# A change to a kernel

A Trainium2 kernel in Tile. Each change is traced through the code before it is run; then its result is given, and at the end why.

## The inputs

From the reference program:

~~~python
D_MODEL = 1024
BATCH = 1
SEQ = 256
DEPTH = 1
N_MEM = 256
EPS = 1e-6
FOX_HEADS = 8
FOX_HEAD_DIM = 64
FOX_WIDTH = FOX_HEADS * FOX_HEAD_DIM
Q_BLOCK = 128
GDN_HEADS = 4
GDN_HEAD_DIM = 128
GDN_WIDTH = GDN_HEADS * GDN_HEAD_DIM
CONV_WIDTH = 4
CHUNK = 64
MIX_WIDTH = FOX_WIDTH + GDN_WIDTH
IN_PROJ_SIZES = (FOX_WIDTH, FOX_WIDTH, FOX_WIDTH, FOX_HEADS,
                 GDN_WIDTH, GDN_WIDTH, GDN_WIDTH, GDN_WIDTH, GDN_HEADS, GDN_HEADS)
IN_PROJ_WIDTH = sum(IN_PROJ_SIZES)
SPLIT_POINTS = tuple(np.cumsum(IN_PROJ_SIZES)[:-1].tolist())
MEM_HEADS = 4
MEM_HEAD_DIM = D_MODEL // MEM_HEADS
D_FF = 2816
FFN_RESIDUAL_WEIGHT = 0.5
CONV_WIDTH_2 = D_MODEL
CONV_TAPS = 31
DIFF_HEADS = 8
DIFF_HEAD_DIM = 64
DIFF_V_DIM = 2 * DIFF_HEAD_DIM
QK_WIDTH = DIFF_HEADS * 2 * DIFF_HEAD_DIM
ATTN_WIDTH = DIFF_HEADS * DIFF_V_DIM
ROPE_THETA = 500000.0
ROPE_DIM = DIFF_HEAD_DIM // 4
IN_SIZES = (CONV_WIDTH_2, CONV_WIDTH_2, QK_WIDTH, QK_WIDTH, ATTN_WIDTH, D_MODEL, D_MODEL)
def setup_inputs(seed=0):
    out = dict(first_inputs(seed))
    for name, value in second_inputs(seed + 1).items():
        if name != "x":
            out[name + "_2"] = value
    return out
def setup_inputs(seed=0):
    import zlib
    import numpy as np
    out = dict(_drawn_inputs(seed))
    spreads = {}
    factors = {'ffn1_post_norm': 3.338,
     'gdn_out_norm': 3.304,
     'mix_post_norm': 2.901,
     'mem_pre_norm': 3.858,
     'mem_kv_norm': 2.733,
     'mem_post_norm': 3.343,
     'ffn2_pre_norm': 4.346,
     'ffn2_post_norm': 6.842,
     'norm1_g_2': 6.874,
     'conv_dw_b_2': 64.0,
     'conv_ln_g_2': 43.695,
     'conv_ln_b_2': 64.0,
     'b_pw2_2': 64.0,
     'q_norm_g_2': 8.0,
     'k_norm_g_2': 8.0,
     'lambda_q1_2': 64.0,
     'lambda_k1_2': 64.0,
     'lambda_q2_2': 8.0,
     'lambda_k2_2': 8.0,
     'subln_g_2': 39.775,
     'norm2_g_2': 6.784,
     'router_bias_2': 8.0}
    for name, (base, spread) in spreads.items():
        noise = np.random.default_rng([zlib.crc32(name.encode()), seed]).standard_normal(out[name].shape)
        drawn = base * np.exp(spread * noise) if base else spread * noise
        out[name] = __import__('jax').numpy.asarray(drawn.astype(out[name].dtype))
    for name, factor in factors.items():
        out[name] = (out[name] * factor).astype(out[name].dtype)
    return out
~~~

## The kernel

This version passes the check below. Parts that the changes do not touch are left out, as marked.

~~~python
import math
from contextlib import ExitStack
import concourse.bass as bass
from concourse import mybir
dt = mybir.dt
F32, F32R, I32 = dt.float32, dt.float32r, dt.int32
AF = mybir.ActivationFunctionType
ALU = mybir.AluOpType
AX = mybir.AxisListType
PSUM = bass.MemoryType.PSUM
P = 128
T = 256
D = 1024
# ... lines 14 to 26 stand in the diff
POOL_CONV, CONV_RATE = (3,), (5, 1)
W2 = 9
LAMBDA_INIT = 0.8 - 0.6 * math.exp(0.0)
# ... lines 30 to 36 stand in the diff
    import numpy as np
    c = np.zeros((P, CW), np.float32)
    def put(name, v):
        o, w = COFF[name]
        c[: v.shape[0], o : o + w] = v
    r, q = np.arange(P)[:, None], np.arange(P)[None, :]
    tri = r <= q
    same = r // 64 == q // 64
    put("ident", r == q)
    put("tri", tri)
    put("triblk", tri & same)
    put("blk1", same)
    c64, c32 = np.arange(64)[None], np.arange(32)[None]
    put("i64", r % 64 == c64)
    put("gmask", np.where(r % 64 <= c64, 0.0, NEG))
    a = r % 32
    put("lvl", np.concatenate(
        [(a // (2 * s) == c32 // (2 * s)) & (a % (2 * s) < s) & (c32 % (2 * s) >= s) for s in (1, 2, 4, 8, 16)], 1))
    put("i32", a == c32)
    put("self", a == np.arange(8)[None])
    diag = np.where(r >= q, 0.0, NEG)
    put("fmask", np.concatenate([diag, 0 * diag, diag], 1))
    put("tris", r < q)
    put("iota1", np.broadcast_to(q + 1, (P, P)))
    i8, j8 = np.arange(64) // 8, np.arange(64) % 8
# ... lines 62 to 67 stand in the diff
    return c
def _freqs():
    import numpy as np
    return np.power(500000.0, -np.arange(0, 16, 2) / 16.0).astype(np.float32)[None]
class Net:
    def __init__(self, tc, A, es):
        self.tc, self.nc, self.A, self.es = tc, tc.nc, A, es
        pool = lambda name, bufs, **k: es.enter_context(tc.tile_pool(name=name, bufs=bufs, **k))
        self.cst = pool("cst", 1)
        self.wraw = pool("wraw", NRAW)
# ... lines 78 to 80 left out
        self.ps = pool("ps", 8, space=PSUM)
# ... lines 82 to 90 left out
        self.h = self.cst.tile([P, 2, D], F32, name="h")
        self.now, self.todo, self.second = 0, [], []
        self.steady = {}
        self.wi, self.wx, self.xp, self.half, self.xi = 0, None, None, None, 0
    def low(self, n):
        return self.tc.high_priority(offset=-n)
    def c(self, name):
        o, w = COFF[name]
        return self.C[:, o - self.C0 : o - self.C0 + w]
    def load_consts(self, pool, first, last):
        self.C0 = COFF[first][0]
        n = sum(COFF[last]) - self.C0
        self.C = pool.tile([P, n], F32, name="C")
        self.nc.sync.dma_start(self.C, self.A["consts"][:, self.C0 : self.C0 + n])
    def psum(self, name="ps"):
        return self.ps.tile([P, 512], F32, name=name, tag="ps")
    def rstd(self, ss, n, mean, out=None, mul=1.0):
        nc = self.nc
        w = ss.shape[-1]
# ... lines 110 to 119 left out
    def split(self, hi, lo, src, eng=None):
        self.nc.scalar.copy(hi, src)
        (eng or self.nc.vector).tensor_sub(lo, src, hi.bitcast(F32))
# ... lines 123 to 131 left out
    def xT(self, tag="xT", bufs=1, kc=8):
# ... lines 133 to 153 left out
    def xtmp(self):
        if self.xp is None:
            x = self.act.tile([P, 2, 512], F32, name="xn", tag="xn", bufs=3)
            self.xp = x[:, 1]
            return x[:, 0]
        x, self.xp = self.xp, None
        return x
    def norm_T(self, src, gain, pre=None, out=None):
        nc = self.nc
        gB = self.gain(gain, D ** 0.5)
        hi, lo = out or self.xT()
        for t in range(2):
# ... lines 166 to 169 left out
            xn = [self.xtmp() for b in range(2)]
# ... lines 171 to 194 left out
    def post_norm(self, fps, gain, mul):
        nc = self.nc
        gB = self.gain(gain, mul * D ** 0.5)
# ... lines 198 to 207 left out
    def gran(self, ap, eng=None):
        nc = self.nc
        kc, n = ap.shape[0] // P, ap.shape[1]
        raw = self.raw([P, kc, n])
        nc.sync.dma_start(raw, ap.rearrange("(c p) n -> p c n", p=P))
        return self.wsplit(raw, eng)
    def raw(self, shape):
        self.wi += 1
        if self.wx is not None:
            tag = MOE_RAW[self.wi % len(MOE_RAW)]
            if tag == "wx":
                return self.wx.tile(shape, F32, name="wx", tag="wx", bufs=WX)
            if tag in ("gB", "xn"):
                return self.act.tile(shape, F32, name="wx", tag=tag, bufs=3)
            if tag == "xT":
                if self.half is None:
                    self.xi = 1 - self.xi
                    x = self.act.tile([P, 2, 1024], F32, name="wx", tag="xTl" if self.xi else "xTh", bufs=1)
                    self.half = x[:, 1]
                    x = x[:, 0]
                else:
                    x, self.half = self.half, None
                return x.rearrange("p (c n) -> p c n", c=shape[1])
        return self.wraw.tile(shape, F32, name="wraw", tag="wraw")
    def wsplit(self, raw, eng=None):
        kc, n = raw.shape[1:]
        out = []
        st = min(kc, max(1, 1024 // n))
        for c in range(0, kc, st):
            hi = self.whi.tile([P, st, n], F32R, name="whi", tag="whi")
            lo = self.wlo.tile([P, st, n], F32R, name="wlo", tag="wlo")
            self.split(hi, lo, raw[:, c : c + st], eng)
            out += [(hi[:, i], lo[:, i]) for i in range(st)]
        return out
# ... lines 242 to 264 left out
    def later(self, n):
        for _ in range(n):
# ... lines 267 to 271 left out
    def drain(self):
        for _, gens in self.steady.values():
            self.steps(gens, -1)
        self.steady = {}
        while self.todo:
            self.now = min(n for n, _ in self.todo)
# ... lines 278 to 281 left out
    def mm3(self, o, x, w, start, stop):
        nc = self.nc
        nc.tensor.matmul(o, x[0], w[0], start=start, stop=False)
        nc.tensor.matmul(o, x[0], w[1], start=False, stop=False)
        return nc.tensor.matmul(o, x[1], w[0], start=False, stop=stop)
    def lin_tok(self, xT, W, c0, n, ps, tmaj=False, eng=()):
        nc = self.nc
        K = W.shape[0] // P
        kc = min(K, 1024 // n)
        ws = []
        for k0 in range(0, K, kc):
            ws.append(list(enumerate(self.gran(W[k0 * P : (k0 + kc) * P, c0 : c0 + n], nc.gpsimd if k0 // kc in eng else None), k0)))
            def go(t, w):
                for k, hl in w:
                    x = [v[:, k, t * P : (t + 1) * P] for v in xT]
                    mm = self.mm3(ps[t][:, :n], x, hl, k == 0, k == K - 1)
                return mm
            if not tmaj:
                for t in range(2):
                    mm = go(t, ws[-1])
                self.tick(mm)
        if tmaj:
            for t in range(2):
                for w in ws:
                    mm = go(t, w)
# ... lines 307 to 322 stand in the diff
                    self.tick(mm)
            return mm
# ... lines 325 to 331 stand in the diff
                    self.mid(mm)
            k += len(w)
        return ps
    def bias_rows(self, vec):
        nc = self.nc
        raw = self.act.tile([33, D], F32, name="brow", tag="gB", bufs=3)
        tmp = self.act.tile([33, D], F32R, name="btmp", tag="gB", bufs=3)
        w = self.mp.tile([33, D], F32R, name="bw")
        nc.sync.dma_start(raw[0:1], vec)
        nc.sync.dma_start(raw[32:33], vec)
        nc.gpsimd.memset(w.bitcast(F32), 0.0)
        nc.scalar.copy(w[0:1], raw[0:1])
        nc.scalar.copy(tmp[32:33], raw[32:33])
        nc.vector.tensor_sub(w[32:33], raw[32:33], tmp[32:33].bitcast(F32))
# ... lines 346 to 350 left out
    def ffn(self, n, pre=None):
        nc, A = self.nc, self.A
        xT = self.norm_T(self.h, A[n + "_pre_norm"], pre)
        wg, wu, wd = A[n + "_w_gate"][0], A[n + "_w_up"][0], A[n + "_w_down"][0]
        with self.tc.tile_pool(name="ffn", bufs=1) as pool:
            hh = pool.tile([P, DFF // P, T], F32R, name="hh")
            hl = pool.tile([P, DFF // P, T], F32R, name="hl")
            def glu(g, u, c0, w):
                k = slice(c0 // P, (c0 + w) // P)
                for t in range(2):
# ... lines 361 to 363 left out
                    self.at(2, lambda s=s, t=t: self.transpose_split(s, hh[:, k], hl[:, k], t))
            for c0 in range(0, DFF, 512):
                w = min(512, DFF - c0)
                g = [self.psum("g") for _ in range(2)]
                u = [self.psum("u") for _ in range(2)]
                self.lin_tok(xT, wg, c0, w, g, c0 == 0)
                self.lin_tok(xT, wu, c0, w, u)
                glu(g, u, c0, w)
            f = self.lin_wide((hh, hl), wd)
# ... lines 373 to 390 stand in the diff
        if at is None:
            r = self.act.tile([n, P], F32, name="rowsT", tag="rowsT", bufs=2)
        else:
            r = self.mp.tile([n, P], F32, name="rowsT", tag=tag, bufs={"ds": 3, "daT": 2}[tag])
        nc.sync.dma_start(r, rows)
        o = dst if dst is not None else self.mp.tile([P, n], F32, name=name)
# ... lines 397 to 400 left out
        if at is None:
# ... lines 402 to 406 left out
        return self.mp.tile([P, 4, T], dtype, name=name, tag="b4", bufs=9)
    def w2(self, name, shape=None):
        return self.mp.tile(shape or [P, 8, 64], F32, name=name, tag="w2", bufs=W2)
    def w1(self, name):
        return self.mp.tile([P, 8, 32], F32, name=name, tag="w1", bufs=8)
    def small(self, name, *shape):
        return self.mp.tile([P, *shape], F32, name=name)
    def mixer(self, pre, host):
        nc, A, tc = self.nc, self.A, self.tc
        W = A["w_in"][0]
        with tc.tile_pool(name="mix", bufs=1) as mp:
            self.mp = mp
            fv = self.b4("fvv").rearrange("p a b -> p (a b)").rearrange("p (t d) -> p t d", t=2)
            self.w2("first"), self.w1("first1")
            self.load_consts(mp, "tri", "fmask")
# ... lines 422 to 427 left out
            ps = [self.psum("fv") for _ in range(2)]
# ... lines 429 to 464 left out
    def gate_consts(self, W):
        nc, A, mp = self.nc, self.A, self.mp
# ... lines 467 to 472 left out
        bias = self.small("gbias", 16)
# ... lines 474 to 486 left out
    def gates(self, xT, gw, st):
        nc, mp = self.nc, self.mp
        xh, xl = xT
        wh, wl, bias, coef, sgn = gw
        ps = self.psum("gt")
# ... lines 492 to 501 left out
        nF, sel = mp.tile([104, T], F32R, name="nF"), mp.tile([104, 8], F32R, name="self")
# ... lines 503 to 612 left out
        ps = self.psum(name)
# ... lines 614 to 625 left out
    def gdn_k(self, st):
# ... lines 627 to 632 left out
        th = lambda v: v.rearrange("p a b -> p (a b)").rearrange("p (t h d) -> p t h d", t=2, h=4)
# ... lines 634 to 704 left out
    def inverse_setup(self, st):
# ... lines 706 to 711 left out
        mm = []
# ... lines 713 to 718 left out
        nc.vector.tensor_sub(TT, self.c("i32").unsqueeze(1).broadcast_to([P, 8, 32]), mm[0])
# ... lines 720 to 727 left out
        ps = self.psum(name)
# ... lines 729 to 743 left out
        ps = self.psum("z")
# ... lines 745 to 758 left out
        ps = self.psum("z")
# ... lines 760 to 766 left out
    def gdn_uw(self, st):
# ... lines 768 to 777 left out
        U = self.b4("u").rearrange("p a b -> p (a b)").rearrange("p (t h d) -> p t h d", t=2, h=4)
# ... lines 779 to 787 left out
    def scan_a(self, st, n):
        nc, S = self.nc, st["S"]
# ... lines 790 to 794 left out
        ps = self.psum("ws")
# ... lines 796 to 804 left out
    def scan_b(self, st, n):
        nc, S, vn = self.nc, st["S"], st["vn"]
# ... lines 807 to 843 left out
    def fox_head(self, h, n, qk, v, g, mT):
        nc, mp = self.nc, self.mp
        q, k = qk
        fmask = self.c("fmask")
# ... lines 848 to 860 left out
                nc.tensor.matmul(pS[:, a:e], g["sel"][b : b + 40, h : h + 1].broadcast_to([40, P]),
                                 g["nF"][b : b + 40, :w],
                                 start=False, stop=True)
# ... lines 864 to 905 left out
    def mem_kv(self, mp):
        nc, A = self.nc, self.A
        W = A["mem_w_kv"][0]
# ... lines 909 to 918 left out
        for c0 in range(0, D, 512):
# ... lines 920 to 923 left out
        for c0 in range(0, D, 512):
# ... lines 925 to 930 left out
        nc, A, tc = self.nc, self.A, self.tc
# ... lines 932 to 964 left out
            p = mp.tile([P, 2, T], F32, name="mp", tag="mp", bufs=3)
# ... lines 966 to 998 left out
        nc, A = self.nc, self.A
# ... lines 1000 to 1004 left out
    def ada_load(self, i, k, pool):
        ws = []
# ... lines 1007 to 1012 left out
    def ada_round(self, i, k, ws, ps):
        nc = self.nc
        for j in range(2):
            for b in range(2):
                q = 64 * j + 32 * b
                mm = nc.tensor.matmul(ps[q : q + 1, :], self.cc[:, k + j : k + j + 1],
# ... lines 1019 to 1021 left out
        nc, A = self.nc, self.A
# ... lines 1023 to 1036 left out
    def ada_jobs(self, rows, every):
        st = {}
        def round(i, k, nxt):
            if k == 0:
                st["ps"] = self.psum("ada")
            ws = st.pop("w") if "w" in st else self.ada_load(i, k, self.mp)
# ... lines 1043 to 1052 left out
    def mod_gain(self, gain, i):
        nc = self.nc
        gB, sB = self.bcast(gain), self.mod_row(i)
# ... lines 1056 to 1058 left out
    def norm_mod_T(self, gain, i, pre):
        nc = self.nc
        gB = self.mod_gain(gain, i + 1)
        hB = self.mod_row(i)
        hi, lo = self.xT()
        for t in range(2):
# ... lines 1065 to 1068 left out
            for b in range(2):
                s = slice(b * 512, b * 512 + 512)
                xn = self.xtmp()
# ... lines 1072 to 1075 left out
    def block(self, pre):
        nc, A, tc = self.nc, self.A, self.tc
        W = A["w_in_2"][0]
# ... lines 1079 to 1114 left out
    def gate(self, xT, W, s, c0, mul=None):
# ... lines 1116 to 1134 left out
        A = self.A
# ... lines 1136 to 1173 left out
    def conv_norm(self, y, n):
        nc, mp = self.nc, self.mp
# ... lines 1176 to 1190 left out
        def mean():
            for _, gens in self.steady.values():
                self.steps(gens, -1)
            out.append(mp.tile([P, 8, T], F32, name="csq", tag="cu", bufs=1))
# ... lines 1195 to 1204 left out
        def norm():
            pr = spread(rs, "rsB")
            out.append(mp.tile([P, 8, T], F32R, name="cyh", tag="cu", bufs=1))
            out.append(mp.tile([P, 8, T], F32R, name="cyl", tag="dqT"))
            hi, lo = out
            for c in (0, 4):
                o = slice(c, c + 4)
                nc.vector.tensor_mul(y[:, o], y[:, o], pr)
                for i in range(c, c + 4):
                    nc.scalar.activation(y[:, i], y[:, i], AF.Silu, scale=self.lng[:, i : i + 1],
                                         bias=self.lnb[:, i : i + 1])
# ... lines 1216 to 1220 left out
        nc, A, mp = self.nc, self.A, self.mp
# ... lines 1222 to 1245 left out
    def lambdas(self):
        nc, A, mp = self.nc, self.A, self.mp
# ... lines 1248 to 1266 left out
        for g, mul in (("q_norm_g_2", 1.0), ("k_norm_g_2", 8.0)):
            gB = mp.tile([P, 64], F32, name=g)
# ... lines 1269 to 1272 left out
    def diff_v(self, xT, W, v, b, tmaj=False):
        ps = [self.psum("dv") for _ in range(2)]
# ... lines 1275 to 1278 left out
        nc, mp = self.nc, self.mp
        cs, sn = self.rope
        ps = [self.psum("dq") for _ in range(2)]
# ... lines 1282 to 1310 left out
    def attn_steps(self, hg, dT, v, sg):
        nc, mp = self.nc, self.mp
# ... lines 1313 to 1349 left out
        def out(h):
# ... lines 1351 to 1362 left out
            y = self.xtmp().rearrange("p (t h d) -> p t h d", t=2, h=2)
# ... lines 1364 to 1369 left out
            nc.vector.tensor_reduce(ss, jk, AX.X, ALU.add)
# ... lines 1371 to 1377 left out
            self.at(2 * j, lambda h=h0 + j: scores(h))
            self.at(2 * j + 3, lambda h=h0 + j: trans(h))
            self.at(2 * j + 4, lambda h=h0 + j: out(h))
    def moe(self, pre):
# ... lines 1382 to 1399 stand in the diff
                upd(t)
            self.wx = None
            self.overflow(h2t, U, gB)
    def logits(self, t, xf, wr, lg):
        nc = self.nc
        for k in range(8):
            mm = nc.tensor.matmul(lg[:, t], xf[:, k, t * P : (t + 1) * P], wr[0][:, k], start=k == 0, stop=k == 7)
        return mm
    def moe_norm(self, pre, each):
        nc, A, mp = self.nc, self.A, self.mp
        th = mp.tile([P, 2, D], F32R, name="h2h")
        tl = mp.tile([P, 2, D], F32R, name="h2l")
        xf = mp.tile([P, 8, T], F32, name="xf", tag="xeh", bufs=LB)
        gB = self.mod_gain(A["norm2_g_2"], 4)
        hB = self.mod_row(3)
        hi, lo = self.xT()
        xs = []
        for t in range(2):
            if pre is not None:
                pre(t)
            x = self.halves(self.h, t)
            xn = [self.xtmp() for _ in range(2)]
            xs.append(xn)
            for b, eng in enumerate((nc.vector, nc.gpsimd)):
                eng.tensor_mul(xn[b], x[b], gB[:, b * 512 : b * 512 + 512])
            rs = self.sumsq(x)
            tp = []
            for b in (1, 0):
                v = nc.vector.scalar_tensor_tensor(xn[b], xn[b], rs, hB[:, b * 512 : b * 512 + 512], ALU.mult, ALU.add)
            for b in (1, 0):
                pt = self.psum("tp")
                for c in range(4):
                    nc.tensor.transpose(pt[:, c * P : (c + 1) * P], xn[b][:, c * P : (c + 1) * P], self.ident)
                o = slice(4 * b, 4 * b + 4), slice(t * P, (t + 1) * P)
                tp.append((o, pt.rearrange("p (c t) -> p c t", c=4)))
                a = nc.scalar.copy(xf[:, o[0], o[1]], tp[-1][1])
# ... lines 1436 to 1446 stand in the diff
        w = mp.tile([P, 8, 64], F32, name="wr", tag="GT", bufs=3)
        nc.sync.dma_start(w, A["w_router_2"][0].rearrange("(c p) n -> p c n", p=P))
        bB = mp.tile([P, 64], F32, name="rbB")
        nc.sync.dma_start(bB, A["router_bias_2"].broadcast_to([P, 64]))
        return w, bB
    def route(self, lg, wr):
        nc, mp = self.nc, self.mp
        bB = wr[1]
        E = 64
        tris, ones, jrow = self.c("tris"), self.ones, self.c("iota1")
        mk = lambda n, w=64: mp.tile([P, 2, w], F32, name=n)
        col = lambda n, w=1: mp.tile([E, w], F32, name=n)
        sc, ch, sel, gates = mk("scores"), mk("choice"), mk("sel"), mk("gates")
        c, n, rem, n128 = col("cnt"), col("nSLQ", 3), col("rem"), col("n128")
        hS, nL, hQ = n[:, 0:1], n[:, 1:2], n[:, 2:3]
        ix, ix1 = col("ix", 6), col("ix1", 3)
        Sel, Off = col("Sel", NSUB), col("Off", NSUB)
# ... lines 1464 to 1471 stand in the diff
        for t in range(2):
            for g in range(8):
                nc.vector.max(m8[:, t, g], ch[:, t, 8 * g : 8 * g + 8])
        gs = mk("gs", 8)
# ... lines 1476 to 1482 left out
        low = self.c("low8").rearrange("p (i j) -> p i j", i=8).unsqueeze(1).broadcast_to([P, 2, 8, 8])
        nc.vector.tensor_mul(c2, c2, low)
        nc.vector.tensor_add(c1, c1, c2)
        gm = mk("gm", 8)
        nc.vector.tensor_reduce(gm, c1, AX.X, ALU.add)
# ... lines 1488 to 1496 left out
            nc.vector.max(v8[:, t], ch[:, t])
            nc.vector.match_replace(mr[:, t], v8[:, t], ch[:, t], 2.0 * NEG)
        nc.vector.tensor_tensor(sel, mr, ch, ALU.is_lt)
        def counts():
# ... lines 1501 to 1507 stand in the diff
            nc.vector.tensor_scalar(hS, rem, 32.5, None, ALU.is_gt)
            nc.vector.scalar_tensor_tensor(hQ, rem, 0.5, hS, ALU.is_gt, ALU.subtract)
        def index():
            pi = self.psum("idx")
            nc.tensor.matmul(pi[:E, 0:3], tris[:E, :E], n, start=True, stop=True)
            nc.tensor.matmul(pi[:E, 3:6], ones[:E, :E], n, start=True, stop=True)
            nc.vector.tensor_scalar(ix1, pi[:E, 0:3], 1.0, None, ALU.add)
            d, g = col("ud", NL), col("ug", NL)
            nc.vector.tensor_scalar(d, jrow[:E, :NL], ix1[:, 1:2], None, ALU.subtract)
            nc.vector.tensor_scalar(g, d, nL, None, ALU.is_lt)
            o1, o2, o3 = slice(0, 4 * NL), slice(4 * NL, 4 * NL + 2 * NS), slice(Q0, Q0 + NQ)
            grp = lambda a, k: a.rearrange("e (u i) -> e u i", i=k)
            wide = lambda a, k: a.unsqueeze(2).broadcast_to([E, a.shape[1], k])
            nc.vector.scalar_tensor_tensor(grp(Sel[:, o1], 4), wide(d, 4), -0.5, wide(g, 4), ALU.is_gt, ALU.mult)
            nc.vector.tensor_scalar(grp(Sel[:, o2], 2), wide(jrow[:E, :NS], 2), ix1[:, 0:1], hS,
# ... lines 1523 to 1533 stand in the diff
            pid = self.psum("ids")
            nc.tensor.matmul(pid[:1, :NSUB], self.c("ecol")[:E], Sel, start=True, stop=True)
            nc.vector.tensor_copy(ids, pid[:1, :NSUB])
        def places():
            den = mp.tile([P, 2], F32, name="den")
            nc.vector.tensor_mul(gates, sel, sc)
            nc.vector.tensor_reduce(den, gates, AX.X, ALU.add)
# ... lines 1541 to 1544 left out
            nc.tensor.matmul(pp[:E, 0:P], sel[:, 0], tris, start=True, stop=True)
            nc.tensor.matmul(pp[:E, P:T], sel[:, 0], ones, start=True, stop=False)
            nc.tensor.matmul(pp[:E, P:T], sel[:, 1], tris, start=False, stop=True)
            for t in range(2):
                nc.tensor.transpose(pg[:E, t * P : (t + 1) * P], sel[:, t], self.ident)
                nc.tensor.transpose(pg[:E, T + t * P : T + (t + 1) * P], gates[:, t], self.ident)
            nc.scalar.copy(pmT, pg[:E, :T])
            nc.scalar.copy(gT, pg[:E, T:])
            nc.vector.scalar_tensor_tensor(pmT, pp[:E, :T], 1.0, pmT, ALU.add, ALU.mult)
        def columns():
            U["Pu"], U["gU"] = self.unit_cols(pmT, gT, Sel, Off, "s")
# ... lines 1556 to 1573 stand in the diff
        ns, n = 4 * nb, 128 * nb
        G = mp.tile([P, 2, 256], F32R, name="G", tag="G", bufs=2)[:, :, :n]
        nc.vector.tensor_tensor(
            G.rearrange("p t (u s) -> p t u s", s=32),
            self.c("iota1")[:, 0:32].unsqueeze(1).unsqueeze(1).broadcast_to([P, 2, ns, 32]),
            Pu[:, :, u0 : u0 + ns].unsqueeze(3).broadcast_to([P, 2, ns, 32]), ALU.is_equal)
        if L:
            xe = [mp.tile([P, 8, 256], F32R, name="xe" + i, tag="xe" + i, bufs=LB)[:, :, :n] for i in "hl"]
        else:
            xe = [mp.tile([P, 8, P], F32, name="xe", tag="xe", bufs=2)]
        for c in range(0, 8, 2):
            ps = self.psum("gx")
            for i in range(2):
                f = slice((c + i) * P, (c + i + 1) * P)
                j = 0
                for t in range(2):
                    for h in (th, tl):
# ... lines 1591 to 1593 left out
            if L:
                self.split(xe[0][:, c : c + 2], xe[1][:, c : c + 2], pv)
# ... lines 1596 to 1600 left out
        for b in range(nb):
            for t in range(2):
                nc.tensor.matmul(pg[:, 8 * b : 8 * b + 8], G[:, t, b * P : (b + 1) * P],
                                 gU[:, t, u0 + 4 * b : u0 + 4 * b + 4].rearrange("p u i -> p (u i)"),
# ... lines 1605 to 1607 left out
        nc.vector.tensor_mul(gm[:, :nb], pg[:, : 8 * nb].rearrange("p (b u i) -> p b u i", b=nb, u=4),
                             self.c("sel4").unsqueeze(1).unsqueeze(3).broadcast_to([P, nb, 4, 2]))
        nc.vector.tensor_reduce(gs[:, :nb], gm[:, :nb].rearrange("p b u i -> p b (u i)"), AX.X, ALU.add)
        pt = self.psum("GT")
        for b in range(nb):
            for t in range(2):
                nc.tensor.transpose(pt[:, b * T + t * P : b * T + (t + 1) * P],
                                    G[:, t, b * P : (b + 1) * P].bitcast(F32), self.ident)
# ... lines 1616 to 1625 stand in the diff
                W, o = (A["w_exp_gu_2"], 2 * i) if i < 4 else (A["w_exp_down_2"], i - 4)
                src = W[0][bass.ds(e, 1)].rearrange("o (c p) n -> p (o c) n", p=P)
                nc.sync.dma_start(w, src[:, o : o + w.shape[1]])
                out[j].append(w)
        return out
    def glu(self, ps, gate, r, ahead):
        nc, mp = self.nc, self.mp
        s = mp.tile([P, 256], F32, name="es", tag="es", bufs=3)
        nc.scalar.activation(s[:r], ps[:r, :256], AF.Silu)
        nc.vector.scalar_tensor_tensor(s[:r], s[:r], gate[:r], ps[:r, 256:], ALU.mult, ALU.mult)
        ahead()
        pt = self.psum("ehT")
        for c in range(2):
            nc.tensor.transpose(pt[:, c * r : (c + 1) * r], s[:r, c * P : (c + 1) * P], self.ident[:r, :r])
        return pt[:, : 2 * r].rearrange("p (c s) -> p c s", c=2)
    def ysplit(self, y, r=P):
        yh = self.mp.tile([P, 512], F32R, name="yh", tag="yh", bufs=2)
# ... lines 1643 to 1654 stand in the diff
        xh, xl = xe
        ps = self.psum("eg")
        for k in range(0, 8, 2):
            for i, (hi, lo) in enumerate(self.wsplit(w[k // 2])):
                c = k + i
                nc.tensor.matmul(ps, xh[:, c], hi, start=c == 0, stop=False)
                nc.tensor.matmul(ps, xh[:, c], lo, start=False, stop=False)
                nc.tensor.matmul(ps, xl[:, c], hi, start=False, stop=c == 7)
        pt = self.glu(ps, gate, P, ahead)
        hh = mp.tile([P, 2, P], F32R, name="ehh", tag="ehh", bufs=2)
        hl = mp.tile([P, 2, P], F32R, name="ehl", tag="ehl", bufs=2)
        self.split(hh, hl, pt)
        wd = self.wsplit(w[4]) + self.wsplit(w[5])
        for b in range(2):
            y = self.psum("y")
            o = slice(b * 512, b * 512 + 512)
            for c, (hi, lo) in enumerate(wd):
                nc.tensor.matmul(y, hh[:, c], hi[:, o], start=c == 0, stop=False)
                nc.tensor.matmul(y, hh[:, c], lo[:, o], start=False, stop=False)
                nc.tensor.matmul(y, hl[:, c], hi[:, o], start=False, stop=c == 1)
            put(b, y)
    def unit_cols(self, pmT, gT, Sel, Off, tag):
        nc, mp = self.nc, self.mp
        E, n = Sel.shape
        nOff = mp.tile([E, n], F32, name="nOff" + tag)
        nc.vector.tensor_scalar(nOff, Off, -1.0, None, ALU.mult)
        pu = self.psum("Pu")
        pg = self.psum("gU")
        for t in range(2):
            s = slice(t * P, (t + 1) * P)
            o = slice(t * n, (t + 1) * n)
            nc.tensor.matmul(pu[:, o], pmT[:, s], Sel, start=True, stop=False)
            nc.tensor.matmul(pu[:, o], self.ones[:E], nOff, start=False, stop=True)
            nc.tensor.matmul(pg[:, o], gT[:, s], Sel, start=True, stop=True)
# ... lines 1689 to 1692 left out
        self.split(gU[:, :, :, 0], gU[:, :, :, 1], pv)
        return Pu, gU
    def unit_multi(self, ws, n, xe, gate, put, ahead):
        nc, mp = self.nc, self.mp
        r = n * len(ws)
        ps = self.psum("eg")
        for k in range(8):
            for i, w in enumerate(ws):
                o = slice(n * i, n * i + n)
                nc.tensor.matmul(ps[o], xe[:, k, o], w[k // 2][:, k % 2], start=k == 0, stop=k == 7)
        pt = self.glu(ps, gate, r, ahead)
        hT = mp.tile([P, 2, P], F32, name="ehT", tag="ehT", bufs=2)
        nc.scalar.copy(hT[:, :, :r], pt)
        for b in range(2):
            y = self.psum("y")
            for c in range(2):
                for i, w in enumerate(ws):
                    o = slice(n * i, n * i + n)
# ... lines 1711 to 1725 stand in the diff
                return
            kind, i = seq[q]
# ... lines 1728 to 1752 stand in the diff
        n, ix = U["n"], U["ix"]
        col = lambda nm, w=1: mp.tile([E, w], F32, name="ov" + nm)
        cnt, nx, xs, ok, nxi = col("c"), col("n", 4), col("x", 4), col("k", 4), mp.tile([1, 1], I32, name="ovi")
        nc.vector.memset(cnt, 0.0)
        for i, cap in enumerate((NS, NL, NQ)):
# ... lines 1758 to 1760 left out
        nc.vector.tensor_scalar(xs[:, 0:1], ix[:, 0:1], -float(NS), nx[:, 1:2], ALU.add, ALU.add)
        nc.vector.tensor_scalar(xs[:, 2:3], ix[:, 2:3], -float(NQ), nx[:, 3:4], ALU.add, ALU.add)
        for i in range(2):
            o = slice(2 * i + 1, 2 * i + 2)
            nc.vector.tensor_scalar(xs[:, o], ix[:, 1:2], i - float(NL), None, ALU.add)
            nc.vector.tensor_scalar(ok[:, o], n[:, 1:2], i + 0.5, None, ALU.is_gt)
        nc.vector.tensor_scalar(ok[:, 0:1], ix[:, 0:1], NS - 0.5, n[:, 0:1], ALU.is_gt, ALU.mult)
        nc.vector.tensor_scalar(ok[:, 2:3], ix[:, 2:3], NQ - 0.5, n[:, 2:3], ALU.is_gt, ALU.mult)
        total = nc.values_load(nxi[0:1, 0:1], min_val=0, max_val=96)
        with tc.For_i(0, total):
            hit, sel, off = col("h", 4), col("s", 4), col("o", 4)
            nc.vector.scalar_tensor_tensor(hit, xs, cnt, ok, ALU.is_equal, ALU.mult)
            nc.vector.tensor_reduce(sel[:, 0:1], hit, AX.X, ALU.add)
            nc.vector.tensor_copy(sel[:, 1:4], sel[:, 0:1].broadcast_to([E, 3]))
# ... lines 1775 to 1780 stand in the diff
            nc.tensor.matmul(pid[:1, :1], self.c("ecol")[:E], sel[:, 0:1], start=True, stop=True)
            ids = mp.tile([1, 1], I32, name="oid")
# ... lines 1783 to 1789 stand in the diff
                    ps = self.psum("ov")
                    g = GT[:, 0, t * P : (t + 1) * P]
                    nc.tensor.matmul(ps, g, yh, start=True, stop=False)
                    nc.tensor.matmul(ps, g, yl, start=False, stop=True)
                    s = slice(b * 512, b * 512 + 512)
                    v = self.xtmp()
                    nc.vector.tensor_mul(v, ps, gB[:, s])
                    nc.vector.tensor_add(self.h[:, t, s], self.h[:, t, s], v)
            self.unit_L(w, [x[:, :, :P] for x in xe], gs[:, 0:1], put, lambda: None)
            nc.vector.tensor_scalar(cnt, cnt, 1.0, None, ALU.add)
    def store(self, pre):
        o = self.A["out"][0].rearrange("(t p) d -> p t d", p=P)
        for t in range(2):
            if pre is not None:
                pre(t)
            self.nc.sync.dma_start(o[:, t], self.h[:, t])
def _net(tc, A, stages):
    with ExitStack() as es:
        net = Net(tc, A, es)
# ... lines 1809 to 1848 left out
    arrays, A = {}, {}
# ... lines 1850 to 1852 left out
        A[name] = nc.dram_tensor("in_" + name, a.shape, dt.from_np(a.dtype), kind="ExternalInput").ap()
    for name, a in (("consts", _consts()), ("freqs", _freqs())):
        arrays["in_" + name] = a
        A[name] = nc.dram_tensor("in_" + name, a.shape, F32, kind="ExternalInput").ap()
# ... lines 1857 to 1861 left out
~~~

## The check

Each version is built for the chip and then run in the instruction-level simulator with its race detector on. The run must end, and the outputs must be finite and agree with the reference within bounds. A version can fail by a data race, a semaphore race, a deadlock, NaN or inf, wrong values, a read of memory that it has not written, or a refusal by the build. The simulator fills memory that was never written with NaN and refuses most reads of bytes that still belong to an earlier tile. Tile gives a tile its slot at its first write; tiles of one tag take their slots in the order in which the code first writes them, while other ready work may be reordered; a deadlock over slots is found when the kernel is built. The race detector takes semaphore waits and drains, with what follows from them, as order. Queue order serves between TensorE's matmuls and transposes, except in the row-tile case below; on another engine it does not order a compute instruction's write after an earlier compute instruction's read, whatever the distance. It also counts as data races, when nothing orders them, two engines on one PSUM bank and 32-partition quadrant, reads included; two matmuls from different row tiles of one tiling mode into one bank and quadrant; and two Pool instructions in which different Q7 cores both read or both write the same 16 partitions, the cores being counted from each operand's start partition. A wait on an engine's compute instruction covers its earlier compute instructions. Most reads of SBUF or PSUM bytes last written under another tensor's name are refused, padding included.

## Change 1, to the kernel above

~~~diff
--- before.py
+++ after.py
@@ -14,13 +14,14 @@
 EPS = 1e-6
 DFF = 2816
 NEG = -1e30
-NL, NS, NQ = 14, 10, 29
+NL, NS, NQ, NX = 14, 10, 27, 2
 Q0 = 4 * NL + 2 * (NS + NS % 2)
-NSUB = Q0 + 4 * ((NQ + 3) // 4)
+X0 = Q0 + 4 * ((NQ + 3) // 4)
+NSUB = X0 + 2 * NX
 NRAW, WX, LB, LAST = 4, 6, 1, 4
 SHARED_POOL = (1, 2, 3)
 SEQL = (0.16, 0.7, 0.4)
-MOE_RAW = ["wx"] * WX + ["gB"] * 3 + ["xn"] * 3 + ["xT"] * 4 + ["wraw"] * NRAW
+MOE_RAW = ["wx"] * WX + ["gB"] * 3 + ["xn"] * 3 + ["wraw"] * NRAW + ["xT"] * 4
 ROUTE = (2, 3, 5, 5, 6)
 AHEAD = 0
 GATE_POOL = (0, 2)
@@ -30,7 +31,8 @@
 TWO_PI = (6.28125, 0.0019350051879882812, 3.0199159819567533e-07)
 COFF, CW = {}, 0
 for _n, _w in (("ident", P), ("tri", P), ("triblk", P), ("blk1", P), ("i64", 64), ("gmask", 64), ("lvl", 5 * 32),
-               ("i32", 32), ("self", 8), ("fmask", 3 * P), ("tris", P), ("iota1", P), ("low8", 64), ("ecol", 1), ("sel4", 4), ("sub", NSUB)):
+               ("i32", 32), ("self", 8), ("fmask", 3 * P), ("tris", P), ("iota1", P), ("low8", 64), ("ecol", 1), ("sel4", 4), ("base", 1), ("xsel", 2 * NX), ("xoff", 2 * NX),
+               ("sub", NSUB)):
     COFF[_n] = (CW, _w)
     CW += _w
 def _consts():
@@ -62,6 +64,10 @@
     put("low8", np.broadcast_to(j8 < i8, (P, 64)))
     put("ecol", np.arange(P)[:, None])
     put("sel4", r // 32 == np.arange(4)[None])
+    put("base", 64 * (r < NX))
+    x = r == np.arange(2 * NX) // 2
+    put("xsel", x)
+    put("xoff", x * (np.arange(2 * NX) % 2 * 32))
     i = np.arange(NSUB)
     i = np.where(i < 4 * NL, i % 4, np.where(i < Q0, (i - 4 * NL) % 2, 0))
     put("sub", np.broadcast_to(32 * i, (P, NSUB)))
@@ -307,16 +313,23 @@
                 if t == 0:
                     self.mid(mm)
             self.tick(mm)
-    def lin_wide(self, xT, W, last=True, eng=None, first=False, bias=None):
-        nc = self.nc
-        K = W.shape[0] // P
-        ps = [[self.psum("lw") for _ in range(2)] for _ in range(2)]
+    def lin_wide_raw(self, W):
+        raw = []
+        for k in range(0, W.shape[0], P):
+            raw.append(self.raw([P, 1, D]))
+            self.nc.sync.dma_start(raw[-1][:, 0], W[k : k + P, :])
+        return raw
+    def lin_wide(self, xT, W, last=True, first=False, bias=None, raw=None, ps=None):
+        nc = self.nc
+        K = W.shape[0] // P if raw is None else len(raw)
+        new = ps is None
+        ps = ps or [[self.psum("lw") for _ in range(2)] for _ in range(2)]
         halves = [slice(b * 512, b * 512 + 512) for b in range(2)]
         def go(t, ws, n):
             for i, (k, hl) in enumerate(ws):
                 x = [v[:, k, t * P : (t + 1) * P] for v in xT]
                 for b, o in enumerate(halves):
-                    mm = self.mm3(ps[t][b], x, [v[:, o] for v in hl], k == 0, last and k == K - 1)
+                    mm = self.mm3(ps[t][b], x, [v[:, o] for v in hl], new and k == 0, last and k == K - 1)
                     if k == 0 and bias is not None:
                         mm = nc.tensor.matmul(ps[t][b], bias[0], bias[1][:, o], start=False, stop=False)
                 if n and i % n == n - 1:
@@ -325,7 +338,10 @@
         k = 0
         while k < K:
             n = LAST if k == 0 and first or k == K - LAST else 1
-            w = [(k + i, self.gran(W[(k + i) * P : (k + i + 1) * P, :], eng)[0]) for i in range(min(n, K - k))]
+            if raw is None:
+                w = [(k + i, self.gran(W[(k + i) * P : (k + i + 1) * P, :])[0]) for i in range(min(n, K - k))]
+            else:
+                w = [(k, self.wsplit(raw[k], nc.gpsimd)[0])]
             for t in range(2):
                 mm = go(t, w, 2 if n > 1 else t)
                 if k == t == 0:
@@ -373,18 +389,28 @@
             return self.post_norm(f, A[n + "_post_norm"], 0.5)
     def psum_feat(self, name="pf"):
         return [self.psum(name)[:, :T] for _ in range(4)]
-    def lin_feat(self, xT, W, c0, ps, eng=(), fine=False):
+    def lin_feat_raw(self, W, c0=0):
+        raw = []
+        for k0 in range(0, W.shape[0], 2 * P):
+            raw.append(self.raw([P, 2, 512]))
+            self.nc.sync.dma_start(raw[-1], W[k0 : k0 + 2 * P, c0 : c0 + 512].rearrange("(c p) n -> p c n", p=P))
+        return raw
+    def lin_feat(self, xT, W, c0, ps, raw=None, eng=()):
         nc = self.nc
         xh, xl = xT
         K = W.shape[0] // P
         for k0 in range(0, K, 2):
-            for k, w in enumerate(self.gran(W[k0 * P : (k0 + 2) * P, c0 : c0 + 512], nc.gpsimd if k0 // 2 in eng else None), k0):
+            if raw is None:
+                ws = self.gran(W[k0 * P : (k0 + 2) * P, c0 : c0 + 512])
+            else:
+                ws = self.wsplit(raw[k0 // 2], nc.gpsimd if k0 // 2 in eng else None)
+            for k, w in enumerate(ws, k0):
                 for m in range(4):
                     hi, lo = [v[:, m * P : (m + 1) * P] for v in w]
                     nc.tensor.matmul(ps[m], hi, xh[:, k], start=k == 0, stop=False)
                     nc.tensor.matmul(ps[m], hi, xl[:, k], start=False, stop=False)
                     mm = nc.tensor.matmul(ps[m], lo, xh[:, k], start=False, stop=k == K - 1)
-                if fine or k % 2:
+                if raw is not None or k % 2:
                     self.tick(mm)
     def cols(self, rows, n, name="cols", dst=None, at=None, tag="ds"):
         nc = self.nc
@@ -1382,18 +1408,23 @@
         nc, A, tc = self.nc, self.A, self.tc
         with tc.tile_pool(name="moe", bufs=1) as mp:
             self.mp = mp
-            self.wx, self.wi = mp, -1
             wr = self.router_weights()
             self.load_consts(mp, "tris", "sub")
             lg = self.psum("lg")[:, : 2 * 64].rearrange("p (t e) -> p t e", t=2)
+            shared = self.lin_feat_raw(A["w_sh_gu_2"][0])
             h2T, h2t, last = self.moe_norm(pre, lambda t, xf: self.logits(t, xf, wr, lg))
+            self.wi, self.wx = -1, mp
+            fixed = self.expert_weights(range(NX))
+            self.wx = None
             U = self.route(lg, wr)
             with ExitStack() as es:
                 for i in last:
                     es.enter_context(tc.issue_after(i.ins))
-                acc = self.shared(h2T)
+                hh = self.shared(h2T, shared)
+                down = self.lin_wide_raw(A["w_sh_down_2"][0])
             self.drain()
-            self.experts(h2t, U, acc)
+            self.wx = mp
+            acc = self.experts(h2t, U, fixed, lambda acc: self.lin_wide(hh, None, last=False, raw=down, ps=acc))
             gB = self.mod_row(5)
             upd = self.add_gated(acc, gB)
             for t in range(2):
@@ -1436,11 +1467,10 @@
             mm = each(t, xf)
             for o, pt in tp:
                 self.split(hi[:, o[0], o[1]], lo[:, o[0], o[1]], pt)
-        with self.low(600):
-            for t in range(2):
-                for b in range(2):
-                    s = slice(b * 512, b * 512 + 512)
-                    self.split(th[:, t, s], tl[:, t, s], xs[t][b], nc.gpsimd)
+        for t in range(2):
+            for b in range(2):
+                s = slice(b * 512, b * 512 + 512)
+                self.split(th[:, t, s], tl[:, t, s], xs[t][b], nc.gpsimd)
         return (hi, lo), (th, tl), (mm, a, v)
     def router_weights(self):
         nc, A, mp = self.nc, self.A, self.mp
@@ -1464,8 +1494,10 @@
         ids = mp.tile([1, NSUB], I32, name="ids")
         pmT, gT = mp.tile([E, T], F32, name="pmT"), mp.tile([E, T], F32, name="gT")
         U = dict(ids=ids, pmT=pmT, gT=gT, n=n, ix=ix)
-        nc.gpsimd.memset(Sel, 0.0)
-        nc.gpsimd.memset(Off, 0.0)
+        base = self.c("base")[:E]
+        for a, k in ((Sel, "xsel"), (Off, "xoff")):
+            nc.gpsimd.memset(a[:, :X0], 0.0)
+            nc.gpsimd.tensor_copy(a[:, X0:], self.c(k)[:E])
         nc.scalar.activation(sc, lg, AF.Sigmoid)
         nc.vector.tensor_add(ch, sc, bB.unsqueeze(1).broadcast_to([P, 2, 64]))
         m8 = mp.tile([P, 2, 8, 8], F32, name="m8")
@@ -1501,7 +1533,7 @@
             pc = self.psum("cnt")
             for t in range(2):
                 nc.tensor.matmul(pc[:E, 0:1], sel[:, t], ones[:, 0:1], start=t == 0, stop=t == 1)
-            nc.vector.tensor_copy(c, pc[:E, 0:1])
+            nc.vector.tensor_scalar(c, pc[:E, 0:1], base, 0.0, ALU.subtract, ALU.max)
             nc.vector.tensor_scalar(nL, c, 192.5, None, ALU.is_gt)
             nc.vector.scalar_tensor_tensor(nL, c, 64.5, nL, ALU.is_gt, ALU.add)
             nc.vector.scalar_tensor_tensor(rem, nL, -128.0, c, ALU.mult, ALU.add)
@@ -1523,11 +1555,11 @@
                                     ALU.is_equal, ALU.mult)
             nc.vector.tensor_scalar(Sel[:, o3], jrow[:E, :NQ], ix1[:, 2:3], hQ, ALU.is_equal, ALU.mult)
             sub = self.c("sub")[:E]
-            nc.vector.tensor_scalar(n128, nL, 128.0, None, ALU.mult)
+            nc.vector.tensor_scalar(n128, nL, 128.0, base, ALU.mult, ALU.add)
             nc.vector.scalar_tensor_tensor(grp(Off[:, o1], 4), wide(d, 4), 128.0, grp(sub[:, o1], 4),
                                            ALU.mult, ALU.add)
-            nc.vector.tensor_mul(Off[:, o1], Off[:, o1], Sel[:, o1])
-            o = slice(4 * NL, NSUB)
+            nc.vector.scalar_tensor_tensor(Off[:, o1], Off[:, o1], base, Sel[:, o1], ALU.add, ALU.mult)
+            o = slice(4 * NL, X0)
             nc.vector.scalar_tensor_tensor(Off[:, o], sub[:, o], n128, Sel[:, o], ALU.add, ALU.mult)
             nc.vector.tensor_copy(ix, pi[:E, 0:6])
         def experts():
@@ -1556,18 +1588,18 @@
         for i, f in zip(ROUTE, (counts, index, experts, places, columns)):
             self.at(i, f)
         return U
-    def shared(self, h2T):
+    def shared(self, h2T, raw):
         nc, A, mp = self.nc, self.A, self.mp
         ps = self.psum_feat("sh")
-        self.lin_feat(h2T, A["w_sh_gu_2"][0], 0, ps, SHARED_POOL, True)
+        self.lin_feat(h2T, A["w_sh_gu_2"][0], 0, ps, raw, SHARED_POOL)
         hh = mp.tile([P, 2, T], F32R, name="shh", tag="yh", bufs=2)
         hl = mp.tile([P, 2, T], F32R, name="shl", tag="yl", bufs=2)
         for m in range(2):
-            s = self.xtmp()[:, :T]
+            s = mp.tile([P, 256], F32, name="es", tag="es", bufs=3)
             nc.scalar.activation(s, ps[m], AF.Silu)
             nc.vector.tensor_mul(s, s, ps[m + 2])
             self.split(hh[:, m], hl[:, m], s)
-        return self.lin_wide((hh, hl), A["w_sh_down_2"][0], last=False, eng=nc.gpsimd)
+        return hh, hl
     def slots(self, h2t, Pu, gU, u0, nb, L):
         nc, mp = self.nc, self.mp
         th, tl = h2t
@@ -1616,10 +1648,11 @@
         GT = mp.tile([P, 2, T], F32R, name="GT", tag="GT", bufs=3)
         nc.scalar.copy(GT[:, :nb], pt[:, : nb * T].rearrange("p (b t) -> p b t", b=nb))
         return xe, GT, gs
-    def expert_weights(self, ids, us):
-        nc, A, mp = self.nc, self.A, self.mp
-        es = [nc.sync.value_load(ids[0:1, u : u + 1], min_val=0, max_val=63) for u in us]
-        out = [[] for _ in us]
+    def expert_ids(self, ids, us):
+        return [self.nc.sync.value_load(ids[0:1, u : u + 1], min_val=0, max_val=63) for u in us]
+    def expert_weights(self, es):
+        nc, A = self.nc, self.A
+        out = [[] for _ in es]
         for i in range(6):
             for j, e in enumerate(es):
                 w = self.raw([P, 2, 512] if i < 4 else [P, 1, D])
@@ -1643,12 +1676,12 @@
         yl = self.mp.tile([P, 512], F32R, name="yl", tag="yl", bufs=2)
         self.split(yh[:r], yl[:r], y[:r])
         return yh[:r], yl[:r]
-    def scatter(self, y, b, GT, acc, last, r=P):
+    def scatter(self, y, b, GT, acc, last, r=P, first=False):
         nc = self.nc
         yh, yl = self.ysplit(y, r)
         for t in range(2):
             g = GT[:r, t * P : (t + 1) * P]
-            nc.tensor.matmul(acc[t][b], g, yh, start=False, stop=False)
+            nc.tensor.matmul(acc[t][b], g, yh, start=first, stop=False)
             nc.tensor.matmul(acc[t][b], g, yl, start=False, stop=last)
     def unit_L(self, w, xe, gate, put, ahead):
         nc, mp = self.nc, self.mp
@@ -1711,15 +1744,15 @@
                     nc.tensor.matmul(y[o], hT[:, c, o], w[4 + c][:, 0, b * 512 : b * 512 + 512],
                                      start=c == 0, stop=c == 1)
             put(b, y)
-    def experts(self, h2t, U, acc):
+    def experts(self, h2t, U, fixed, shared):
         ids, Pu, gU = U["ids"], U["Pu"], U["gU"]
         nS, nQ = (NS + 1) // 2, (NQ + 3) // 4
         seq = [(SEQL[0] + (i + 0.5) / NL * SEQL[1], "L", i) for i in range(NL)]
         seq += [((i + SEQL[2]) / nS, "S", i) for i in range(nS)]
         seq += [((i + 1.0) / nQ if i < nQ - 1 else 0.0, "Q", i) for i in range(nQ)]
-        seq = [q[1:] for q in sorted(seq)]
-        first = dict(L=0, S=4 * NL, Q=Q0)
-        cnt = dict(L=NL, S=nS, Q=nQ)
+        seq = [("X", 0)] + [q[1:] for q in sorted(seq)]
+        first = dict(L=0, S=4 * NL, Q=Q0, X=X0)
+        cnt = dict(L=NL, S=nS, Q=nQ, X=1)
         ready = {}
         def slots(q):
             if q == len(seq):
@@ -1728,25 +1761,30 @@
             nb = 2 if kind == "L" else 1
             if i % nb == 0:
                 ready[kind, i // nb] = self.slots(h2t, Pu, gU, first[kind] + 4 * i, min(nb, cnt[kind] - i), kind == "L")
+        acc = [[self.psum("acc") for _ in range(2)] for _ in range(2)]
+        def ahead(q):
+            if q == 1:
+                shared(acc)
+            slots(q + 1)
         slots(0)
         for q, (kind, i) in enumerate(seq):
             last = q == len(seq) - 1
             nb = 2 if kind == "L" else 1
             u0 = first[kind] + 4 * i
             xe, GT, gs = ready[kind, i // nb]
-            ahead = lambda: slots(q + 1)
             j = i % nb
             xj = [x[:, :, j * P : (j + 1) * P] for x in xe]
             GTj, gate = GT[:, j], gs[:, j : j + 1]
             if kind == "L":
-                w = self.expert_weights(ids, [u0])[0]
-                self.unit_L(w, xj, gate, lambda b, y: self.scatter(y, b, GTj, acc, last), ahead)
+                w = self.expert_weights(self.expert_ids(ids, [u0]))[0]
+                self.unit_L(w, xj, gate, lambda b, y: self.scatter(y, b, GTj, acc, last), lambda: ahead(q))
             else:
-                n = 64 if kind == "S" else 32
-                k = min(NS - 2 * i, 2) if kind == "S" else min(NQ - 4 * i, 4)
-                ws = self.expert_weights(ids, [u0 + n // 32 * v for v in range(k)])
+                n, k = dict(S=(64, min(NS - 2 * i, 2)), Q=(32, min(NQ - 4 * i, 4)), X=(64, NX))[kind]
+                ws = fixed if kind == "X" else self.expert_weights(
+                    self.expert_ids(ids, [u0 + n // 32 * v for v in range(k)]))
                 self.unit_multi(ws, n, xj[0], gate,
-                                lambda b, y: self.scatter(y, b, GTj, acc, last, n * k), ahead)
+                                lambda b, y: self.scatter(y, b, GTj, acc, last, n * k, q == 0), lambda: ahead(q))
+        return acc
     def overflow(self, h2t, U, gB):
         nc, mp, tc = self.nc, self.mp, self.tc
         E = 64
@@ -1775,6 +1813,8 @@
             nc.vector.tensor_add(off[:, 0:1], hit[:, 0:1], hit[:, 2:3])
             nc.vector.scalar_tensor_tensor(off[:, 0:1], off[:, 0:1], n[:, 1:2], hit[:, 3:4], ALU.mult, ALU.add)
             nc.vector.tensor_scalar(off[:, 0:1], off[:, 0:1], 128.0, None, ALU.mult)
+            nc.vector.scalar_tensor_tensor(off[:, 0:1], sel[:, 0:1], self.c("base")[:E], off[:, 0:1],
+                                           ALU.mult, ALU.add)
             for i in range(1, 4):
                 nc.vector.scalar_tensor_tensor(off[:, i : i + 1], sel[:, 0:1], 32.0 * i, off[:, 0:1], ALU.mult, ALU.add)
             pid = self.psum("ids")
@@ -1783,7 +1823,7 @@
             nc.vector.tensor_copy(ids, pid[:1, :1])
             Pu, gU = self.unit_cols(U["pmT"], U["gT"], sel, off, "o")
             xe, GT, gs = self.slots(h2t, Pu, gU, 0, 1, True)
-            w = self.expert_weights(ids, [0])[0]
+            w = self.expert_weights(self.expert_ids(ids, [0]))[0]
             def put(b, y):
                 yh, yl = self.ysplit(y)
                 for t in range(2):
~~~

### Trace

1. Hunks in order.
 - Constants: `NQ` 29→27, new `NX = 2`, `X0`, `NSUB`. `MOE_RAW` puts "wraw" before "xT".
 - Consts: new columns `base`, `xsel`, `xoff` before `sub`.
 - `lin_wide_raw`, and `lin_wide` with `raw`/`ps`. `lin_feat_raw`, and `lin_feat` with `raw`.
 - `moe`: shared weights load early, experts 0 and 1 load as `fixed`, `down` loads early, `acc` comes from `experts`.
 - `moe_norm`: `self.low(600)` is gone.
 - `route`: tails of `Sel`/`Off` are copied; counts and offsets use `base`.
 - `shared`: `s` moves from tag xn to es and hh/hl are returned.
 - `expert_ids` is split off, `scatter` gets `first`, `experts` gets unit X, and `overflow` adds base.

2. Numbers. Q0 = 56 + 20 = 76, X0 = 76 + 4·7 = 104, NSUB = 108. Before, it was 76 + 4·8 = 108, so `ids`, `Sel` and `Pu` keep their shapes. C grows by 9 floats, 36 bytes. The total cannot be formed from the printed lines, and the growth is small.

3. New constants. `r` is [128,1] and `x = r == np.arange(4) // 2` is [128,4]. Expert 0 gets columns 104 and 105, expert 1 gets 106 and 107, with offsets 0, 32, 0, 32. The range `"tris", "sub"` passed to `load_consts` covers base, xsel and xoff, because all three stand before sub. They are loaded before `route` reads them.

4. Are `Sel` and `Off` fully written? The memset fills columns 0..103 and `a[:, X0:]` fills 104..107. `o3` covers 76..102, and column 103 stays zero in both. `o = slice(4 * NL, X0)` leaves the tail alone. Both Pool instructions start at partition 0, so each core keeps its own partitions, and their columns are disjoint.

5. Is each token counted once? For experts 0 and 1, X takes ranks 1..64 and `c` becomes max(count − 64, 0). L gives (128·d + sub + base)·Sel; S and Q give (sub + 128·nL + base)·Sel. Overflow adds `sel * base` after its multiplication by 128, before the sub-offsets for 1..3. An expert 0 with 100 tokens has c = 36, hence one S unit at offset 64, covering ranks 65..128. One with 40 has c = 0, and X's spare slots match no rank. The pointer scalar `base` is a [64,1] fp32 SBUF operand at partition 0, so the mixed pointer/immediate forms are legal. Values agree.

6. Raw buffers, first trips. `lin_feat_raw` runs with `self.wx` None: K = 1024 gives four tiles, filling the four wraw slots. Then `self.wi, self.wx = -1, mp`, and `fixed` asks for 6·2 = 12: wi 0..11, six wx, three gB, three xn. Next, `down` asks for two with wx None, taking wraw and moving wi to 13. When `self.wx = mp` returns, wi 14 and 15 are wraw and 16..19 are xT. The reordered list matches this count.

7. Can `fixed` hang on xn or gB? All three slots of each tag are held until unit X reads them. `moe_norm`'s four `xtmp` calls precede `fixed` and are read by the splits to `th`/`tl`, which need no later tile. The old `self.xtmp()[:, :T]` in `shared` would have needed xn with X still ahead; it is now tag es. Its removal takes two calls away, so the half-tile parity is kept. The printed route functions take their tiles from `mp` under other names. Lines left out of `route` are not guessed at; `mod_row(5)` comes after the experts.

8. The second unit. The sort key 0.0 belongs to Q with i = nQ − 1 = 6, so seq[1] = ("Q", 6) and k = min(27 − 24, 4) = 3. It loads 18 raws, wi 14..31: two wraw, four xT halves, then the twelve slots of `fixed`. Could it need a wraw slot still held by `down`? wi 31 ends at xn, and wraw returns at 32, in seq[2], after `ahead(1)` has consumed `down`. The xT halves follow h2T's last reads in `shared`. No cycle there. A middle unit of four Q experts takes 24 raws; its gate/up matmuls need only the first 16, and those free the slots that the last raws reuse.

9. yh and yl. `shh`/`shl` hold one of two slots each until `ahead(1)`. Unit X calls `ysplit` twice in between. Would the second call wait for `shh`, whose reader `lin_wide` accumulates behind the very scatter that is waiting? That would be a cycle if slots rotated strictly. The allocator takes from a free pool: the first yh tile is freed by its scatter matmuls, and the second takes that slot. No hang, merely one slot in use.

10. PSUM. `acc` is four tiles of one bank, first written in X's scatter with `start=first`, q == 0, K = 128 and M = 128 over 512 columns. The Trainium skill states that such a first matmul clears the whole bank's bits on the quadrants written, and each accumulator owns its bank. The yl matmul adds. `lin_wide` at q = 1 has `new` False, so start is False and stop is False; it adds. The last unit stops. Four banks remain for eg, gx, gg, GT, ehT and y. Previously the same four accumulators were held through the experts.

11. `lin_wide` with raw: K = 2, `K - LAST` = −2 never matches, n = 1. `wsplit` of [P,1,1024] gives one pair of [P,1024], sliced by halves. `lin_feat` with raw gives two pairs per [P,2,512] and ticks 8 times; `ROUTE` ends at 6, and `self.drain()` finishes leftovers before `experts`. `down` is written by DMA and read under its own tiles.

12. Unit Q6 has r = 96. `pt[:, c * r ...]`, `identity[:r, :r]`, `hT[:, :, :r]` and `GT[:r]` stay consistent, and rows 96..127 are never read. Outputs start at partitions 0, 32 and 64. All contractions start at partition 0, so no second row tile meets a bank.

13. Static ids: `bass.ds(e, 1)` with e = 0 or 1 gives an ordinary slice. The dropped `eng`/`fine` parameters could matter only to callers in unprinted lines; the printed ffn call passes none.

14. GT's three slots: at most an L pair, the current unit and the next. xe has two: current and next. es has three. `ahead` is called within its own iteration, so `q` is right.

15. Forecast: no fault was reached. The riskiest new access is the `shh`/`shl` pair kept across unit X's `ysplit`, closed by free-pool slots and by `if q == 1: shared(acc)`. Next comes `fixed` holding all gB and xn slots, closed by `s` moving to tag es. The version should pass; the remaining doubt lies in slots or space in unprinted lines.

Verdict before the run: it passes the check (chance of passing: 77 in 100).

### Result

The version passed the check.

## Why change 1 passed

A near version deadlocked:

~~~text
DeadlockException: Deadlock detected!
Tile wraw_9153 (needed by I-9154, InstDMACopy from kernel.py::1651) is waiting for a slot of tag 'wraw' (without tag= or offset=, a tile's tag is its name) of pool 'wraw' (bufs=4); all of that tag's slots are held by wraw_9145, wraw_9147, wraw_9149, wraw_9151.
Tile G_9709 (needed by I-9710, InstTensorTensor from kernel.py::1598) is waiting for a slot of tag 'G' (without tag= or offset=, a tile's tag is its name) of pool 'moe' (bufs=2); all of that tag's slots are held by G_9458, G_9533.
If the tiles on a line above must be live at the same time, raise bufs= for their tag or give some of them another tag.
[cut]
~~~

From that version to this one (the hunks that bear on the fault; 10 others are left out):

~~~diff
--- before.py
+++ after.py
@@ -1404,15 +1414,16 @@
             shared = self.lin_feat_raw(A["w_sh_gu_2"][0])
             h2T, h2t, last = self.moe_norm(pre, lambda t, xf: self.logits(t, xf, wr, lg))
-            self.wi = -1
-            self.wx, fixed = mp, self.expert_weights(range(NX))
-            self.wx, wx = None, self.wx
+            self.wi, self.wx = -1, mp
+            fixed = self.expert_weights(range(NX))
+            self.wx = None
             U = self.route(lg, wr)
             with ExitStack() as es:
                 for i in last:
                     es.enter_context(tc.issue_after(i.ins))
-                acc = self.shared(h2T, shared)
+                hh = self.shared(h2T, shared)
+                down = self.lin_wide_raw(A["w_sh_down_2"][0])
             self.drain()
-            self.wx = wx
-            self.experts(h2t, U, acc, fixed)
+            self.wx = mp
+            acc = self.experts(h2t, U, fixed, lambda acc: self.lin_wide(hh, None, last=False, raw=down, ps=acc))
             gB = self.mod_row(5)
             upd = self.add_gated(acc, gB)
@@ -1590,5 +1600,5 @@
             nc.vector.tensor_mul(s, s, ps[m + 2])
             self.split(hh[:, m], hl[:, m], s)
-        return self.lin_wide((hh, hl), A["w_sh_down_2"][0], last=False, eng=nc.gpsimd)
+        return hh, hl
     def slots(self, h2t, Pu, gU, u0, nb, L):
         nc, mp = self.nc, self.mp
@@ -1752,4 +1762,9 @@
             if i % nb == 0:
                 ready[kind, i // nb] = self.slots(h2t, Pu, gU, first[kind] + 4 * i, min(nb, cnt[kind] - i), kind == "L")
+        acc = [[self.psum("acc") for _ in range(2)] for _ in range(2)]
+        def ahead(q):
+            if q == 1:
+                shared(acc)
+            slots(q + 1)
         slots(0)
         for q, (kind, i) in enumerate(seq):
~~~

The easiest place to break is where the twelve tiles of `fixed` get their slots. `raw` uses the `MOE_RAW` list only when `self.wx` is not None; otherwise every tile is a `wraw`, of which there are four. The passing version sets `self.wi, self.wx = -1, mp` first, then calls `self.expert_weights(range(NX))`: six wx, three gB, three xn.

The near version wrote `self.wx, fixed = mp, self.expert_weights(range(NX))`. Python evaluates the right side first, so all twelve loads saw None. The message fits: `wraw_9145`, `wraw_9147`, `wraw_9149`, `wraw_9151` hold the tag and `wraw_9153` is a fifth in a row, while `MOE_RAW` never gives more than four in a row.

The message does not show why the first four were never freed; this is likely. `shared` still called `lin_wide`, whose `down` loads were later wraw tiles. In code order the first writes of its four accumulators stand before those of the PSUM tiles of `slots` and unit X, and tiles of one tag are first written in code order (the stated rule). Those accumulators waited for `fixed`, and `fixed` for unit X. `G_9458` and `G_9533` stuck fits that. The passing version also removes this link: `lin_wide` runs inside `ahead(1)`, and X's `scatter` first writes `acc`.

On a chip. No chip run of this version is shown, and a pass in the simulator leaves that open.

The trace in hindsight. Step 6 decided it: it counts 12 tiles for `fixed` after `self.wi, self.wx = -1, mp`, then two wraw for `down`, and 6 + 3 + 3 = 12 recounts. The trace did not ask what happens if `self.wx` is set late, nor follow the first-write order of the PSUM tag; step 10 gives where `acc` is first written, its accumulate flags and the bank count, but not the order among that tag's tiles. Step 15 ranks the yh/yl pair first, which the near run does not single out. The pass settles the slot doubts of steps 7, 8 and 9 for the build. Step 7 left `route`'s unprinted lines open, and step 13's unprinted callers are settled only in that the build ran. Step 9 rested on the free-pool description of the allocator.

To carry over. When a change makes tile loads depend on a mode held in an attribute, check that the attribute is set in a statement before the call, since a tuple assignment evaluates its call first. Then count each tag's live tiles, and follow first-write order through a shared tag such as the PSUM one.
